# A change to a kernel

A Trainium2 kernel in raw Bass. Each change is traced through the code before it is run; then its result is given, and at the end why.

## The inputs

From the reference program:

~~~python
D_MODEL = 2048
BATCH = 1
SEQ = 512
DEPTH = 1
CHUNK = 64
Q_BLOCK = 128
FOX_HEADS = 8
FOX_HEAD_DIM = 128
GDN_HEADS = 8
GDN_HEAD_DIM = 128
GDN_CONV = 4
D_FF = 5632
FFN_CONV = 3
EPS = 1e-6
FOX_W = FOX_HEADS * FOX_HEAD_DIM
GDN_W = GDN_HEADS * GDN_HEAD_DIM
MIX_W = FOX_W + GDN_W
IN_SIZES = (3 * FOX_W, FOX_HEADS, 3 * GDN_W, GDN_HEADS, GDN_HEADS, GDN_W)
IN_COLS = 3 * FOX_W + FOX_HEADS + 4 * GDN_W + 2 * GDN_HEADS
kernel_name = "hybrid_fox_gdn_convffn_block"
_drawn_inputs = setup_inputs
def setup_inputs(seed: int = 0) -> dict:
    key = jax.random.key(seed)
    ks = jax.random.split(key, 24)
    f32 = jnp.float32
    def nrm(k, shape, s):
        return s * jax.random.normal(k, shape, f32)
    def gain(k, n):
        return 1.0 + 0.05 * jax.random.normal(k, (DEPTH, n), f32)
    dt = jnp.exp(jax.random.uniform(ks[10], (DEPTH, GDN_HEADS), f32,
                                    minval=math.log(1e-3), maxval=math.log(1e-1)))
    return {
        "x": nrm(ks[0], (BATCH, SEQ, D_MODEL), 1.0),
        "c": nrm(ks[1], (BATCH, D_MODEL), 1.0),
        "w_ada": nrm(ks[2], (DEPTH, D_MODEL, 6 * D_MODEL), D_MODEL ** -0.5),
        "b_ada": nrm(ks[3], (DEPTH, 6 * D_MODEL), 0.02),
        "norm_mix_pre": gain(ks[4], D_MODEL),
        "norm_mix_post": gain(ks[5], D_MODEL),
        "w_in": nrm(ks[6], (DEPTH, D_MODEL, IN_COLS), D_MODEL ** -0.5),
        "fox_forget_bias": jax.random.uniform(ks[7], (DEPTH, FOX_HEADS), f32, minval=1.0, maxval=5.0),
        "fox_out_norm": gain(ks[8], FOX_HEAD_DIM),
        "gdn_conv_w": nrm(ks[9], (DEPTH, GDN_CONV, 3 * GDN_W), GDN_CONV ** -0.5),
        "gdn_A_log": jnp.log(jax.random.uniform(ks[11], (DEPTH, GDN_HEADS), f32, minval=1.0, maxval=16.0)),
        "gdn_dt_bias": dt + jnp.log(-jnp.expm1(-dt)),
        "gdn_out_norm": gain(ks[12], GDN_HEAD_DIM),
        "w_out": nrm(ks[13], (DEPTH, MIX_W, D_MODEL), MIX_W ** -0.5),
        "norm_ffn_pre": gain(ks[14], D_MODEL),
        "norm_ffn_post": gain(ks[15], D_MODEL),
        "w_up": nrm(ks[16], (DEPTH, D_MODEL, 2 * D_FF), D_MODEL ** -0.5),
        "ffn_conv_w": nrm(ks[17], (DEPTH, FFN_CONV, 2 * D_FF), FFN_CONV ** -0.5),
        "ffn_conv_b": nrm(ks[18], (DEPTH, 2 * D_FF), 0.02),
        "w_down": nrm(ks[19], (DEPTH, D_FF, D_MODEL), D_FF ** -0.5),
    }
def setup_inputs(seed=0):
    import zlib
    import numpy as np
    out = dict(_drawn_inputs(seed))
    spreads = {}
    factors = {'gdn_out_norm': 3.521, 'ffn_conv_b': 5.917}
    for name, (base, spread) in spreads.items():
        noise = np.random.default_rng([zlib.crc32(name.encode()), seed]).standard_normal(out[name].shape)
        drawn = base * np.exp(spread * noise) if base else spread * noise
        out[name] = __import__('jax').numpy.asarray(drawn.astype(out[name].dtype))
    for name, factor in factors.items():
        out[name] = (out[name] * factor).astype(out[name].dtype)
    return out
~~~

## The kernel

This version passes the check below. Parts that the changes do not touch are left out, as marked.

~~~python
from contextlib import ExitStack
import numpy as np
import concourse.bass as bass
from concourse import mybir
F32 = mybir.dt.float32
F32R = mybir.dt.float32r
ACT = mybir.ActivationFunctionType
ALU = mybir.AluOpType
AX = mybir.AxisListType
P = 128
T = 512
D = 2048
KB = D // P
NH = 8
HD = 128
# ... lines 16 to 27 left out
NCK = T // CK
# ... lines 29 to 32 left out
U_GDN_A = 3
# ... lines 34 to 48 left out
V_MIXPOST, V_FFNPRE, V_FFNPOST = 352, 480, 608
class Idx:
    def __init__(self, base, stride=0, reg=None):
        if isinstance(reg, int):
            base, stride, reg = base + stride * reg, 0, None
        self.base, self.stride, self.reg = base, stride, reg
    def __add__(self, k):
        return Idx(self.base + k, self.stride, self.reg)
    def __mul__(self, k):
        return Idx(self.base * k, self.stride * k, self.reg)
    def __floordiv__(self, k):
        assert self.stride % k == 0
        return Idx(self.base // k, self.stride // k, self.reg)
    def __mod__(self, k):
        assert self.stride % k == 0
        return self.base % k
    @property
    def v(self):
        return self.base if self.reg is None or self.stride == 0 else self.reg * self.stride + self.base
class Chain:
    def __init__(self, eng, sem):
        self.eng, self.sem, self.at = eng, sem, Idx(0)
    def __call__(self, ins):
        self.at = self.at + 1
        ins.then_inc(self.sem, 1)
        self.eng.wait_ge(self.sem, self.at.v)
    def loop(self, reg, per):
        self.base, self.per = self.at.base, per
        self.at = Idx(self.base, per, reg)
    def end(self, times):
        got = self.at.base - self.base
        assert got == self.per, f"{self.sem}: the body counts {got}, not {self.per}"
        self.at = Idx(self.base + self.per * times)
# ... lines 82 to 87 left out
def build(nc, I, consts, out):
# ... lines 89 to 95 left out
    with ctx:
        def sb(name, cols, dt=F32, where=None):
            return (where or ctx).enter_context(nc.sbuf_tensor(name, [P, cols], dt))
        def sem(name):
            return ctx.enter_context(nc.semaphore(name))
# ... lines 101 to 108 left out
        vec = sb("vec", 768)
        mod = sb("mod", 96)
        cond = sb("cond", KB)
        s_mix, s_ffn, g_mix, g_ffn = (sb(n, KB) for n in ("s_mix", "s_ffn", "g_mix", "g_ffn"))
        idone = sb("idone", 2 * P)
        ident, ones = idone[:, 0:P], idone[:, P:2 * P]
        eps = sb("eps", 2)
        ph0 = ExitStack()
# ... lines 117 to 122 stand in the diff
        ph0.close()
# ... lines 124 to 126 left out
        ada_acc1 = sb("ada_acc1", 512, F32, ph1)
# ... lines 128 to 133 left out
        sq_t = sb("sq_t", T, F32, ph1)
        fin = [sb(f"fin{b}", T, F32, ph1) for b in range(2)]
        oT = sb("oT", 512, F32, ph1)
        st1 = sb("st1", 32, F32, ph1)
# ... lines 138 to 158 left out
        g_t = sb("g_t", T, F32, ph2d)
        v_t = sb("v_t", T, F32, ph2d)
# ... lines 161 to 164 left out
        acc = [ctx.enter_context(nc.psum_tensor(f"acc{b}", [P, T], F32)) for b in range(2)]
        nb = ctx.enter_context(nc.psum_tensor("nb", [P, T], F32))
        G = [ctx.enter_context(nc.psum_tensor(f"G{b}", [P, T], F32)) for b in range(5)]
# ... lines 168 to 175 left out
        POFF = [0, 128, 384, 768]
        def cs(c, n=P):
            return cst[:, c - 2 * P:c - 2 * P + n]
# ... lines 179 to 185 stand in the diff
            ks_done qs_done up_ready attn_ready lt_done x_ready upb_ready y_done ys_ready z_done
            xt_final xr_done vn_ready vnt_ready av_done kv_done s_decayed state_ready
            o_ready so_ready oss_ready orr_ready on_ready ot_done ot_evac y_stored
            fox_v_done fox_vt_ready fox_s_done fox_m_ready fox_p_ready fox_pt_done fox_pt_ready fox_pv_done
            y_early y_mid y_late g_late y_last y_mul y_hi y_split
            xb_in0 xb_in1 xb_t xb_ready sq_out ssum_ready nsum_done r_ready a_scaled x1_even x1_odd xsq_ready nsum2_done
# ... lines 192 to 198 stand in the diff
        step_in = [S["step_in0"], S["step_in1"]]
        ada_landed = [S[f"ada_landed{b}"] for b in range(4)]
# ... lines 201 to 226 left out
        def _(sp):
            def wait(s, count):
                sp.wait_ge(s, count.v)
            def load_unit(u, src, blocks=KB):
                if u.base >= 2:
                    wait(S["lo_ready"], u * 2 + -2)
                dst = raw[:, (u % 2) * 2048:(u % 2 + 1) * 2048].rearrange("p (k c) -> p k c", k=blocks)
                sp.dma_start(dst, src.rearrange("(k p) c -> p k c", p=P)).then_inc(raw_landed[u % 2], 16)
            def in_cols(col0, head):
                return w_in[:, bass.ds((head * P + col0).v, P)]
# ... lines 237 to 247 stand in the diff
            sp.dma_start(idone[:, :], consts[:, 0:2 * P]).then_inc(S["const_in"], 16)
            sp.dma_start(eps[:, :], consts[:, C_EPS:C_EPS + 2]).then_inc(S["const_in"], 16)
# ... lines 250 to 293 left out
            for g in range(2):
                first = U_STEP1 if g else U_STEP0
                load_unit(Idx(first), in_cols(0 if g else GDN_COL0, Idx(0 if g else GRP)))
                last = (U_GDN_A + 12 if g == 0 else U_STEP0 + 12) - 2
# ... lines 298 to 359 left out
            def out_loads(k):
                if k.base >= 2:
                    wait(S["xb_t"], k + -1)
                cols = bass.ds((k * P).v, P)
# ... lines 364 to 414 left out
        def _(pe):
            mm = nc.tensor.matmul
            def unit_matmuls(u, a, first=None):
                if a.base >= 2:
                    pe.wait_ge(S["acc_evac"], (a + -1).v)
                for half in range(2):
# ... lines 421 to 423 left out
                    for kk in range(8):
# ... lines 425 to 432 left out
                        last = mm(acc[u % 2][:, :], lo[:, c], xs(x_hi, k), start=False, stop=k == KB - 1)
# ... lines 434 to 436 left out
            def pair_matmuls(u, a, order, ready):
# ... lines 438 to 440 left out
                def block(v, k, at):
# ... lines 442 to 453 left out
                    last = mm(bank, lo[:, c], xs(x_hi, k), start=False, stop=at == KB - 1)
# ... lines 455 to 466 left out
            def run(stream, n):
                for _ in range(n):
                    next(stream)
            def per_head(out_, lhs, rhs):
                for h in range(GRP):
                    c = slice(h * P, (h + 1) * P)
                    last = mm(out_[:, c], lhs[:, c], rhs[:, c], start=True, stop=True)
                return last
            def turn(out_, in_):
                for h in range(GRP):
                    c = slice(h * P, (h + 1) * P)
# ... lines 478 to 498 stand in the diff
                mm(nb[:, :], ones, sq_t[:, :], start=True, stop=True).then_inc(S["ssq_done"], 1)
# ... lines 500 to 502 left out
            for b in range(4):
                pe.wait_ge(S["x_scaled"], b + 1)
                for k4 in range(4):
                    idx = 4 * b + k4
                    if idx >= 2:
                        pe.wait_ge(S["xn_ready"], idx - 1)
                    for j in range(4):
                        k = 4 * k4 + j
                        last = nc.tensor.transpose(G[2 + idx % 2][:, j * P:(j + 1) * P],
                                                   x_tok[:, b * D + k * P:b * D + (k + 1) * P], ident)
                    last.then_inc(S["xt_done"], 1)
                if b == 0:
                    pe.wait_ge(S["vecrows_in"], 11 * 16)
                    for r in range(1, 6):
                        last = nc.tensor.transpose(G[1][:, (r - 1) * P:r * P] if r < 5 else G[4][:, 0:P],
# ... lines 518 to 524 stand in the diff
                run(st, 24)
            st = unit_matmuls(Idx(2), Idx(2))
            run(st, 12)
            pe.wait_ge(S["acc_evac"], 1)
            turn(G[0], at_t).then_inc(S["fab_t"], 1)
            run(st, 14)
            pe.wait_ge(S["fab_lg"], 1)
            mm(G[1][:, 0:64], cs(C_INC), so_t[:, 0:64], start=True, stop=True)
            mm(G[1][:, 64:128], ones, so_t[:, 0:64], start=True, stop=True).then_inc(S["fab_cum"], 1)
            run(st, 22)
            pe.wait_ge(S["fab_dve"], 2)
            for c in range(NCK):
                last = nc.tensor.transpose(G[2][0:2 * NH, c * P:(c + 1) * P], so_t[:, 128 + c * 16:144 + c * 16], ident)
            last.then_inc(S["rows_t"], 1)
            with pe.Fori(0, 2) as i:
                for p in range(2):
                    hh = Idx(p, 2, i)
                    for j in range(3):
                        st = unit_matmuls(Idx(U_GDN_A + 3 * p + j, 6, i), Idx(U_GDN_A + 3 * p + j, 6, i))
# ... lines 544 to 548 left out
            def step(n, g, p, u, norms):
# ... lines 550 to 553 left out
                st = gen()
# ... lines 555 to 587 left out
                run(st, 8)
                pe.wait_ge(S["vn_ready"], (n + 1).v)
                per_head(G[1], at_t, vn_t).then_inc(S["av_done"], 1)
                run(st, 6)
                pe.wait_ge(S["vnt_ready"], (n + 1).v)
                per_head(G[2], kt_t, vnt_t).then_inc(S["kv_done"], 1)
# ... lines 594 to 605 stand in the diff
                        n = Idx(4 * g + p, 2, i)
                        step(n, g, p, Idx((U_STEP1 if g else U_STEP0) + 3 * p, 6, i),
                             None if g else (n + GRP) * 2)
                if g == 0:
                    run(unit_matmuls(Idx(U_GATE_C), Idx(U_GATE_C)), 48)
            def attend(m, p, streams):
# ... lines 612 to 616 left out
                st = gen()
# ... lines 618 to 630 left out
                for b in range(4):
                    pe.wait_ge(S["fox_p_ready"], (m * 4 + b + 1).v)
                    for j in range(b + 1):
                        last = nc.tensor.transpose(G[1 + b][:, j * P:(j + 1) * P],
# ... lines 635 to 639 left out
                for b in range(4):
                    for j in range(b + 1):
                        last = mm(G[0][:, b * P:(b + 1) * P], PT_t[:, POFF[b] + j * P:POFF[b] + (j + 1) * P],
                                  vtok_t[:, j * P:(j + 1) * P], start=j == 0, stop=j == b)
                last.then_inc(S["fox_pv_done"], 1)
                run(st, gaps[3])
                pe.wait_ge(S["on_ready"], (n + 1).v)
                turn(G[1], o_t).then_inc(S["ot_done"], 1)
                run(st, len(streams) * 48 - sum(gaps))
            for second in range(2):
                with pe.Fori(0, 2) as i:
                    for p in range(2):
# ... lines 652 to 665 stand in the diff
                    pe.wait_ge(S["xb_ready"], (k + -1).v)
                    pe.wait_ge(xb_in[p], ((k // 2 + 1) * 16).v)
                    turn(G[p], x_blk[p]).then_inc(S["xb_t"], 1)
                    run(unit_matmuls(k + U_OUT, k + U_OUT), 48)
            pe.wait_ge(S["ssum_ready"], KB + 1)
            mm(nb[:, :], ones, g_t[:, :], start=True, stop=True).then_inc(S["nsum_done"], 1)
            for k in range(KB):
                pe.wait_ge(S["xsq_ready"], k + 1)
                mm(G[0][:, :], ones, sqs[k % 2][:, :], start=k == 0, stop=k == KB - 1).then_inc(S["nsum2_done"], 1)
            def ffn(at):
# ... lines 676 to 679 left out
                for q in range(4):
                    for half in range(2):
# ... lines 682 to 684 left out
                        for kk in (2 * half, 2 * half + 1):
                            if q == 0:
                                pe.wait_ge(S["hidden_ready"], at(kk + 1, 4).v)
                            for dt in range(4):
# ... lines 689 to 693 left out
                                last = mm(G[dt][:, :], lo[:, c], xs(hid_hi, kk), start=False, stop=kk == 3)
# ... lines 695 to 710 left out
        def _(act):
# ... lines 712 to 741 left out
            def evac_gdn(u):
                act.wait_ge(S["piece_used"], (u * 2 + 2).v)
                A(pre[:, 3:], acc[u % 2][:, :], ACT.Copy).then_inc(S["acc_evac"], 1)
            def post_gdn(u, hh, j):
                act.wait_ge(S["conv_ready"], (hh * 3 + j + 1).v)
                if j < 2:
                    ch(A(act_t[:, :], act_t[:, :], ACT.Silu))
                    A(sq_t[:, :], act_t[:, :], ACT.Square).then_inc(S["sq_ready"], 1)
# ... lines 750 to 753 left out
                    store_fin(f, qkv_at(0, hh, 2))
# ... lines 755 to 765 stand in the diff
                act.dma_start(x_tok[:, b * D:(b + 1) * D], I["x"][0, b * P:(b + 1) * P, :]).then_inc(S[f"x_in{b}"], 16)
# ... lines 767 to 786 stand in the diff
                    act.wait_ge(S["mod_ready"], k // 4 + 1)
# ... lines 788 to 793 stand in the diff
            prep(Idx(5), after_pair=True)
            post_plain(Idx(1), ACT.Silu, gate_at(Idx(0)))
            act.wait_ge(S["fab_t"], 1)
            A(ta_t, G[0][:, :], ACT.Copy).then_inc(S["fab_k"], 1)
            act.wait_ge(S["cst_in"], 64)
            ch(A(hb[:, 24:32], hb[:, 16:24], ACT.Exp))
            act.wait_ge(S["fab_dve"], 1)
            ch(A(D_t[:, 128:192], D_t[:, 64:128], ACT.Exp, scale=-1.0))
            ch(A(D_t[:, 192:256], D_t[:, 128:192], ACT.Ln, bias=eps[:, 1:2]))
            A(D_t[:, 256:288].rearrange("p (c h) -> p c h", c=NCK),
              heads(ta_t)[:, :, 16:24], ACT.Exp, scale=-1.0).then_inc(S["fab_act"], 1)
# ... lines 805 to 807 left out
            A(Up_t[:, 0:96], D_t[:, 320:416], ACT.Exp).then_inc(S["fab_act"], 1)
# ... lines 809 to 814 left out
            ch(A(X_t[0:2 * NH, :], G[2][0:2 * NH, :], ACT.Copy))
            act.dma_start(rows_d[0:NH, :], X_t[0:NH, :]).then_inc(S["fab_stored"], 16)
            act.dma_start(rows_d[NH:2 * NH, :], X_t[NH:2 * NH, :]).then_inc(S["fab_stored"], 16)
# ... lines 818 to 824 stand in the diff
                        u = Idx(U_GDN_A + 3 * p + j, 6, i)
# ... lines 826 to 832 left out
                ch.end(2)
            prep(Idx(2 * U_GATE_B + 2))
            prep(Idx(2 * U_GATE_B + 3))
# ... lines 836 to 844 stand in the diff
                act.dma_start(dst[0], dst[1]).then_inc(S["y_stored"], 16)
            def step(n, g, p, c, u, hh):
                prep(u * 2 + 2)
                act.wait_ge(S["dif_ready"], (n + 1).v)
                A(D_t, D_t, ACT.Exp).then_inc(S["d_ready"], 1)
                act.wait_ge(S["tok_done"], (n + 1).v)
                A(kt_t, G[2][:, :], ACT.Copy)
                A(R_t, G[3][:, :], ACT.Copy).then_inc(S["tok_evac"], 1)
                prep(u * 2 + 3)
                for l in range(NL):
                    act.wait_ge(S["y_done"], (n * NL + l + 1).v)
                    A(Ys_t, G[2][:, :], ACT.Copy).then_inc(S["ys_ready"], 1)
# ... lines 857 to 882 left out
                act.wait_ge(S["y_stored"], ((n + 1) * 16).v)
            def evac(u, c, j, hh):
                if hh is not None:
                    evac_gdn(u + j)
                else:
# ... lines 888 to 894 stand in the diff
                    ch.end(2)
# ... lines 896 to 899 left out
            def attend(m, p, second, us):
# ... lines 901 to 903 left out
                A(vtok_t, G[0][:, :], ACT.Copy).then_inc(S["fox_vt_ready"], 1)
# ... lines 905 to 909 left out
                for b in range(4):
                    act.wait_ge(S["fox_pt_done"], (m * 4 + b + 1).v)
                    w_ = (b + 1) * P
                    A(PT_t[:, POFF[b]:POFF[b] + w_], G[1 + b][:, 0:w_], ACT.Copy).then_inc(S["fox_pt_ready"], 1)
# ... lines 914 to 923 left out
                if not second:
                    prep(us[0] * 2 + 7)
# ... lines 926 to 940 stand in the diff
            for at, kb in enumerate(Y_ORDER):
# ... lines 942 to 946 left out
                A(xs(x_hi, kb), y_at[kb], ACT.Copy).then_inc(S["y_hi"], 1)
            def out_post(k, a, used):
                act.wait_ge(S["piece_used"], used.v)
                act.wait_ge(S["ssum_ready"], (k + 1).v)
                A(sqs[0][:, :], acc[a][:, :], ACT.Square).then_inc(S["sq_out"], 1)
                A(accT[:, bass.ds((k * T).v, T)], acc[a][:, :], ACT.Copy).then_inc(S["acc_evac"], 1)
# ... lines 953 to 956 left out
            with act.Fori(0, KB // 2 - 1) as i:
                for p in range(2):
# ... lines 959 to 961 left out
                    prep(u * 2 + 3)
# ... lines 963 to 978 stand in the diff
                    A(xs(accT, k), xs(accT, k), ACT.Identity, bias=mod[:, 48 + k:49 + k]).then_inc(S["h2_sh"], 1)
                    act.wait_ge(S["h2_sh"], k // 2 + 1)
                    A(xs(x_hi, k), xs(accT, k), ACT.Copy).then_inc(S["h2_hi"], 1)
                else:
                    A(xs(x_hi, k), xs(accT, k), ACT.Identity, bias=mod[:, 48 + k:49 + k]).then_inc(S["h2_hi"], 1)
            def ffn(at, final):
                for j in range(GRP):
                    for val in range(2):
# ... lines 987 to 998 left out
                        else:
                            act.wait_ge(S["hidden_tmp"], at(j + 1, GRP).v)
                            A(xs(hid_hi, j), v_t[:, :], ACT.Copy).then_inc(S["hidden_hi"], 1)
# ... lines 1002 to 1010 left out
            for k in range(KB):
                act.wait_ge(S["acc_added"], FB // GRP * 16 - 15 + k)
                if k >= 2:
# ... lines 1014 to 1021 stand in the diff
                    act.wait_ge(out_stored[k % 2], 16 * (k // 2))
                A(o_tok[k % 2][:, :], G[k % 2][:, :], ACT.Copy).then_inc(S["out_evac"], 1)
# ... lines 1024 to 1036 stand in the diff
                pool.wait_ge(S["up_ready"], (n + 1).v)
                for l in range(NL):
                    if l >= 2:
                        pool.wait_ge(S["y_done"], (n * NL + (l - 1)).v)
                    TT(heads(Upb[l % 2]), heads(Up_t), mask(C_MU + P * (l + 1)), ALU.mult).then_inc(S["upb_ready"], 1)
                    if l == 1:
                        pool.wait_ge(S["qs_done"], (n + 1).v)
                        TT(heads(S_t), heads(S_t), over_free(sct[p][:, 16:20]), ALU.mult).then_inc(S["s_decayed"], 1)
                pool.wait_ge(S["vn_ready"], (n + 1).v)
                TT(heads(vnt_t), heads(vn_t), over_free(sct[p][:, 12:16]), ALU.mult).then_inc(S["vnt_ready"], 1)
# ... lines 1047 to 1077 left out
        def _(v):
            TT, TS, STT = nc.vector.tensor_tensor, nc.vector.tensor_scalar, nc.vector.scalar_tensor_tensor
# ... lines 1080 to 1087 left out
            def ada_add(sl, k4, tile, total):
                first = tile is adw0
                if first:
                    v.wait_ge(ada_landed[k4], ((sl + 1) * 16).v)
                else:
                    v.wait_ge(ada_in[k4 % 2], ((sl * 2 + (k4 // 2 + 1 - 16)) * 16).v)
                b = k4 if first else k4 % 2
                for kk in range(4):
                    k = 4 * k4 + kk
                    src = tile[:, b * 2048 + kk * 512:b * 2048 + (kk + 1) * 512]
                    if k == 0:
                        ch(TS(total[:, :], src, cond[:, 0:1], None, ALU.mult))
                    else:
# ... lines 1101 to 1107 stand in the diff
                v.wait_ge(S["ada_sum_done"], (done + 1).v)
                TT(mod[:, bass.ds((sl * 4).v, 4)], nb[:, at:at + 4], vec[:, bass.ds((sl * 4).v, 4)], ALU.add)\
                    .then_inc(S["ada_taken"], 1)
            def conv_gdn(u, hh, j):
                v.wait_ge(S["acc_evac"], (u + 1).v)
                ch(TS(act_t[:, :], pre[:, 3:3 + T], cw[:, 4 * j + 3:4 * j + 4], None, ALU.mult))
                for tap in (2, 1):
                    ch(STT(act_t[:, :], pre[:, tap:tap + T], cw[:, 4 * j + tap:4 * j + tap + 1], act_t[:, :], ALU.mult, ALU.add))
                STT(act_t[:, :], pre[:, 0:T], cw[:, 4 * j:4 * j + 1], act_t[:, :], ALU.mult, ALU.add)\
                    .then_inc(S["conv_ready"], 1)
                if j == 2:
                    v.wait_ge(S["conv_ready"], (hh * 3 + 3).v)
# ... lines 1120 to 1125 stand in the diff
                    .then_inc(S["mul_ready"], 1)
            def conv_weights(hh):
                src = vec[:, V_GCONV:V_GCONV + 96].rearrange("p (t q h) -> p q t h", t=CONV, q=3)
# ... lines 1129 to 1131 left out
            ch(nc.vector.memset(rstd0[:, :], 0.0))
# ... lines 1133 to 1147 stand in the diff
                v.wait_ge(S["ada_taken"], Idx(2, 2, i).v)
                ch(TS(s_mix[:, bass.ds(Idx(0, 4, i).v, 4)], mod[:, bass.ds(Idx(16, 4, i).v, 4)], 1.0, None, ALU.add))
                TT(s_mix[:, bass.ds(Idx(0, 4, i).v, 4)], s_mix[:, bass.ds(Idx(0, 4, i).v, 4)],
                   vec[:, bass.ds(Idx(V_MIXPRE, 4, i).v, 4)], ALU.mult).then_inc(S["mod_ready"], 1)
                ch.end(4)
            v.wait_ge(S["h_ready"], KB)
            nc.vector.memset(st1[:, 20:21], 0.0).then_inc(S["step_free"], 1)
            nc.vector.memset(st1[:, 21:22], 0.0).then_inc(S["step_free"], 1)
# ... lines 1156 to 1184 left out
            for c in range(1, NCK):
                for c2 in range(c):
                    ch(TT(rw[:, c, 0:8], rw[:, c, 0:8], Tt[:, c2, 0:8], ALU.add))
# ... lines 1188 to 1191 left out
            for kind, tile, at in ((0, D_t, 320), (1, D_t, 288), (2, Up_t, 0), (3, Up_t, 32), (4, Up_t, 64)):
                for g in range(2):
                    dst = BM_t[:, 80 * g:80 * g + 80].rearrange("p (c s) -> p c s", c=NCK)[:, :, 4 * kind:4 * kind + 4]
# ... lines 1195 to 1201 stand in the diff
                    for j in range(3):
# ... lines 1203 to 1208 left out
                ch.end(2)
            prep(Idx(2 * U_GATE_B + 2))
            prep(Idx(2 * U_GATE_B + 3))
            def finish_o(n):
                v.wait_ge(S["so_ready"], (n + 1).v)
# ... lines 1214 to 1219 stand in the diff
            def step(n, g, p, u, hh):
# ... lines 1221 to 1229 left out
                TT(Up_t, ta_t, D_t, ALU.mult).then_inc(S["up_ready"], 1)
# ... lines 1231 to 1279 left out
                TT(S_t, S_t, G[2][:, :], ALU.add).then_inc(S["state_ready"], 1)
# ... lines 1281 to 1285 left out
                ada_take(n + 8, n + 8)
                if hh is not None:
                    conv_gdn(u + 2, hh, 2)
# ... lines 1289 to 1295 stand in the diff
                    ch.end(2)
# ... lines 1297 to 1299 left out
            def attend(m, p, second, u):
# ... lines 1301 to 1318 left out
                TT(heads(o_t), heads(G[0][:, :]), over_free(st1[:, 16:20]), ALU.mult).then_inc(S["o_ready"], 1)
# ... lines 1320 to 1323 left out
                ada_add(m + 16, 2, adw1, ada_acc1)
                if not second:
                    prep(u * 2 + 5)
                ada_add(m + 16, 3, adw1, ada_acc1)
                if not second:
                    prep(u * 2 + 6)
# ... lines 1330 to 1345 stand in the diff
                    v.wait_ge(S["y_early"], 11 * 16)
# ... lines 1347 to 1350 left out
                TT(y_at[kb], y_at[kb], g_at[kb - NH], ALU.mult).then_inc(S["y_mul"], 1)
# ... lines 1352 to 1365 left out
            prep(Idx(2 * U_OUT + 4))
# ... lines 1367 to 1372 stand in the diff
                    u = k + U_OUT
                    prep(u * 2 + 2)
                    keep_x(k, p)
# ... lines 1376 to 1381 stand in the diff
                if k % 2 == 0:
                    v.wait_ge(S["a_scaled"], k + 1)
# ... lines 1384 to 1389 stand in the diff
                if k % 2:
                    v.wait_ge(S["h2_hi"], k)
                    STT(xs(x_lo, k - 1), xs(accT, k - 1), mod[:, 47 + k:48 + k], xs(x_hi, k - 1).bitcast(F32),
                        ALU.add, ALU.subtract).then_inc(h2_ready[0], 1)
            ch(nc.vector.memset(fpre[:, 0:2], 0.0))
            def ffn(at, final):
                taps = vec[:, V_FCONV:V_FCONV + 512].rearrange("p (r c) -> p r c", r=4)
# ... lines 1397 to 1399 left out
                for j in range(GRP):
                    for val in range(2):
# ... lines 1402 to 1409 left out
                        dst = (v_t if val else g_t)[:, :]
# ... lines 1411 to 1423 left out
                for q in range(4):
# ... lines 1425 to 1429 left out
                    for dt in range(4):
# ... lines 1431 to 1436 left out
                        TT(xs(accT, 4 * q + dt), xs(accT, 4 * q + dt), G[dt][:, :], ALU.add).then_inc(S["acc_added"], 1)
            with v.Fori(0, FB // GRP - 1) as i:
                ch.loop(i, 2 + 4 * (2 + 3))
                ffn(lambda b, s: Idx(b, s, i), False)
# ... lines 1441 to 1446 stand in the diff
                    v.wait_ge(S["fin_a"], k + 1)
                    TT(xs(accT, k), xs(accT, k), xs(x1T, k), ALU.add).then_inc(fin_x[0], 1)
# ... lines 1449 to 1479 left out
    return run(nc, [arrays], core_ids=[0]).results[0]["out"]
~~~

## The check

Each version is built for the chip and then run in the instruction-level simulator with its race detector on. The run must end, and the outputs must be finite and agree with the reference within bounds. A version can fail by a data race, a semaphore race, a deadlock, NaN or inf, wrong values, a read of memory that it has not written, or a refusal by the build. The simulator fills memory that was never written with NaN and refuses most reads of bytes that still belong to an earlier tile.

## Change 1, to the kernel above

~~~diff
--- before.py
+++ after.py
@@ -117,6 +117,7 @@
         x_tok = sb("x_tok", 4 * D, F32, ph0)
         adw0 = sb("adw0", 4 * 2048, F32, ph0)
         ada_acc0 = [sb(f"ada_acc0{b}", 512, F32, ph0) for b in range(2)]
+        ada_last = [sb(f"ada_last{b}", 512, F32, ph0) for b in range(2)]
         rows_in = sb("rows_in", 768, F32, ph0)
         rstd0 = sb("rstd0", 8, F32, ph0)
         junk0 = sb("junk0", D, F32, ph0)
@@ -179,7 +180,7 @@
         names = """raw_landed0 raw_landed1 fab_in hi_ready lo_ready piece_used acc_evac
             const_in modrows_in vecrows_in x_in0 x_in1 x_in2 x_in3 cleared vec_t vec_ready cond_ready x_scaled xt_done xn_ready
             ada_landed0 ada_landed1 ada_landed2 ada_landed3 ada_in0 ada_in1 ada_used ada_sum_done ada_taken
-            mod_ready h_tmp h_hi_done h_ready
+            x_rms x_rstd ada_scaled ada_last_ready mod_ready h_tmp h_hi_done h_ready
             cst_in fab_t fab_k fab_e1 fab_dve fab_act fab_lg fab_cum rows_t rows_ready scal_ready fab_stored
             conv_ready sq_ready ssq_done rs_ready mul_ready stored0 stored1
             step_in0 step_in1 step_free bm_ready dif_ready d_ready scores_done tok_done tok_evac
@@ -192,7 +193,7 @@
             r2_ready h2_tmp h2_sh h2_hi h2_even h2_odd acc_zero
             fconv_ready silu_ready hidden_tmp hidden_hi hidden_ready down_done acc_added
             osq_ready nsum3_done r3_ready fin_a fin_even fin_odd out_t out_evac out_stored0 out_stored1
-            dve_chain act_chain""".split()
+            dve_chain act_chain pool_chain""".split()
         S = {n: sem(n) for n in names}
         raw_landed = [S["raw_landed0"], S["raw_landed1"]]
         stored = [S["stored0"], S["stored1"]]
@@ -237,11 +238,11 @@
             def load_ada(sl, k4, tile, turn=None):
                 if turn is None:
                     b, landed_ = k4 % 2, ada_in[k4 % 2]
-                    wait(S["ada_used"], sl * 4 + (k4 - 17))
+                    wait(S["ada_used"], sl * 4 + (k4 - 9))
                 else:
                     b, landed_ = k4, ada_landed[k4]
                     if turn.base >= 1:
-                        wait(*((S["ada_used"], turn * 2 + (k4 - 1)) if k4 < 2 else (S["ada_sum_done"], turn)))
+                        wait(*((S["ada_used"], turn * 3 + (k4 - 2)) if k4 < 3 else (S["ada_last_ready"], turn)))
                 sp.dma_start(tile[:, b * 2048:(b + 1) * 2048].rearrange("p (k c) -> p k c", k=4),
                              w_ada[k4 * 512:(k4 + 1) * 512, bass.ds((sl * 512).v, 512)]
                              .rearrange("(k p) c -> p k c", p=P)).then_inc(landed_, 16)
@@ -478,21 +479,17 @@
                     last = nc.tensor.transpose(out_[:, c], in_[:, c], ident)
                 return last
             def ada_sum(sl, tile):
-                pe.wait_ge(S["ada_used"], (sl * 4 + (4 - 16)).v)
+                pe.wait_ge(S["ada_used"], (sl * 4 + (4 - 8)).v)
                 for c in range(4):
                     last = mm(nb[:, c:c + 1], tile[:, c * P:(c + 1) * P], ones[:, 0:1], start=True, stop=True)
                 last.then_inc(S["ada_sum_done"], 1)
             def ada_sum0(turn, tile, at):
-                for k4 in (2, 3):
-                    pe.wait_ge(ada_landed[k4], 16 * (turn + 1))
+                pe.wait_ge(S["ada_used"], 3 * turn + 3)
+                pe.wait_ge(S["ada_last_ready"], turn + 1)
                 for c in range(4):
-                    dst = nb[:, at + c:at + c + 1]
-                    for k in range(8, KB):
-                        col = (k // 4) * 2048 + (k % 4) * 512 + c * P
-                        mm(dst, adw0[:, col:col + P], cond[:, k:k + 1], start=k == 8, stop=False)
-                    if c == 0:
-                        pe.wait_ge(S["ada_used"], 2 * turn + 2)
-                    last = mm(dst, tile[:, c * P:(c + 1) * P], ones[:, 0:1], start=False, stop=True)
+                    dst, cols = nb[:, at + c:at + c + 1], slice(c * P, (c + 1) * P)
+                    mm(dst, tile[:, cols], ones[:, 0:1], start=True, stop=False)
+                    last = mm(dst, ada_last[turn % 2][:, cols], ones[:, 0:1], start=False, stop=True)
                 last.then_inc(S["ada_sum_done"], 1)
             def sum_squares(cc):
                 pe.wait_ge(S["sq_ready"], (cc + 1).v)
@@ -518,7 +515,6 @@
                                                    rows_in[:, r * P:(r + 1) * P], ident)
                     last.then_inc(S["vec_t"], 1)
             st = pair_matmuls(Idx(U_FAB), Idx(U_FAB), list(range(KB)), lambda at: pe.wait_ge(S["h_ready"], at + 1))
-            pe.wait_ge(S["cond_ready"], 1)
             for i in range(4):
                 for s_ in range(2):
                     ada_sum0(2 * i + s_, ada_acc0[s_][:, :], 4 * s_)
@@ -594,12 +590,11 @@
                 run(st, 4)
                 if norms is not None:
                     sum_squares(norms + 1)
-                run(st, 8)
+                run(st, 12)
                 pe.wait_ge(S["on_ready"], (n + 1).v)
                 turn(G[3], o_t).then_inc(S["ot_done"], 1)
+                ada_sum(n + 8, ada_acc1)
                 run(st, 6)
-                ada_sum(n + 8, ada_acc1)
-                run(st, 4)
             for g in range(2):
                 with pe.Fori(0, 2) as i:
                     for p in range(2):
@@ -652,14 +647,14 @@
                         m = Idx(4 * second + p, 2, i)
                         us = [Idx(U_FOXB + p, 2, i)] if second else [Idx(U_FOXA + 3 * p + j, 6, i) for j in range(3)]
                         attend(m, p, us)
-            pe.wait_ge(S["ada_taken"], 24)
-            ada_sum(Idx(23), ada_acc1)
             st = pair_matmuls(Idx(U_OUT), Idx(U_OUT), Y_ORDER, lambda at: pe.wait_ge(S["y_split"], at + 1))
-            run(st, 80)
+            run(st, 60)
             for k in range(2):
                 pe.wait_ge(xb_in[k], 16)
                 turn(G[k], x_blk[k]).then_inc(S["xb_t"], 1)
-            run(st, 16)
+            pe.wait_ge(S["ada_taken"], 24)
+            ada_sum(Idx(23), ada_acc1)
+            run(st, 36)
             with pe.Fori(0, KB // 2 - 1) as i:
                 for p in range(2):
                     k = Idx(2 + p, 2, i)
@@ -755,11 +750,15 @@
             def norm_gdn(hh, j):
                 cc = hh * 2 + j
                 act.wait_ge(S["ssq_done"], (cc + 1).v)
-                ch(A(sq_t[:, :], nb[:, :], ACT.Ln, bias=eps[:, 0:1]))
-                A(sq_t[:, :], sq_t[:, :], ACT.Exp, scale=-0.5).then_inc(S["rs_ready"], 1)
+                A(sq_t[:, :], nb[:, :], ACT.Sqrt, bias=eps[:, 0:1]).then_inc(S["rs_ready"], 1)
             def store_normed(u, hh, j):
                 act.wait_ge(S["mul_ready"], (hh * 2 + j + 1).v)
                 store_fin(u + -1, qkv_at(0, hh, j))
+            def ada_scale(turn):
+                act.wait_ge(ada_landed[3], 16 * (turn + 1))
+                for kk in range(4):
+                    rows = adw0[:, 6144 + kk * 512:6144 + (kk + 1) * 512]
+                    A(rows, rows, ACT.Copy, scale=cond[:, 12 + kk:13 + kk]).then_inc(S["ada_scaled"], 1)
             act.wait_ge(S["cleared"], 2)
             A(rstd0[:, 4:5], rstd0[:, 5:6], ACT.Copy).then_inc(S["ot_evac"], 1)
             for b in range(4):
@@ -767,20 +766,25 @@
             act.wait_ge(S["const_in"], 32)
             act.wait_ge(S["vec_ready"], 1)
             A(cond[:, :], vec[:, V_C:V_C + KB], ACT.Silu).then_inc(S["cond_ready"], 1)
+            act.wait_ge(S["cond_ready"], 1)
+            for b in range(4):
+                act.wait_ge(S[f"x_in{b}"], 16)
+                ch(A(junk0[:, :], x_tok[:, b * D:(b + 1) * D], ACT.Square, accum_out=rstd0[:, b:b + 1]))
+            A(rstd0[:, 0:4], rstd0[:, 0:4], ACT.Sqrt, scale=1.0 / D, bias=eps[:, 0:1]).then_inc(S["x_rms"], 1)
+            act.wait_ge(S["x_rstd"], 1)
             for b in range(4):
                 xb = x_tok[:, b * D:(b + 1) * D]
-                act.wait_ge(S[f"x_in{b}"], 16)
-                ch(A(junk0[:, :], xb, ACT.Square, accum_out=rstd0[:, b:b + 1]))
-                ch(A(rstd0[:, b:b + 1], rstd0[:, b:b + 1], ACT.Ln, scale=1.0 / D, bias=eps[:, 0:1]))
-                ch(A(rstd0[:, b:b + 1], rstd0[:, b:b + 1], ACT.Exp, scale=-0.5))
                 A(xb, xb, ACT.Copy, scale=rstd0[:, b:b + 1]).then_inc(S["x_scaled"], 1)
                 for k4 in range(4):
                     idx = 4 * b + k4
                     act.wait_ge(S["xt_done"], idx + 1)
                     A(xnT[:, :].rearrange("p (k t) -> p k t", k=KB)[:, 4 * k4:4 * k4 + 4, b * P:(b + 1) * P],
                       G[2 + idx % 2][:, :].rearrange("p (k t) -> p k t", k=4), ACT.Copy).then_inc(S["xn_ready"], 1)
+                if b == 1:
+                    ada_scale(0)
             for pc in range(4):
                 prep(Idx(pc))
+            ada_scale(1)
             act.wait_ge(S["xn_ready"], 16)
             for k in range(KB):
                 if k % 4 == 0:
@@ -788,6 +792,9 @@
                 A(xs(xnT, k), xs(xnT, k), ACT.Identity, scale=s_mix[:, k:k + 1], bias=mod[:, k:k + 1]).then_inc(S["h_tmp"], 1)
                 act.wait_ge(S["h_tmp"], k + 1)
                 A(xs(x_hi, k), xs(xnT, k), ACT.Copy).then_inc(S["h_hi_done"], 1)
+                if k % 4 == 3 and k < KB - 1:
+                    ada_scale(k // 2 + 1)
+                    ada_scale(k // 2 + 2)
             prep(Idx(4))
             act.wait_ge(S["piece_used"], 3)
             A(at_t, acc[0][:, :], ACT.Copy).then_inc(S["acc_evac"], 1)
@@ -818,7 +825,7 @@
             ch.loop(None, 0)
             ch.end(1)
             with act.Fori(0, 2) as i:
-                ch.loop(i, 10)
+                ch.loop(i, 6)
                 for p in range(2):
                     hh = Idx(p, 2, i)
                     for j in range(3):
@@ -836,9 +843,10 @@
             post_plain(Idx(U_GATE_B), ACT.Silu, gate_at(Idx(2)))
             def norm_o(n):
                 act.wait_ge(S["oss_ready"], (n + 1).v)
-                ch(A(st1[:, 4:8], st1[:, 0:4], ACT.Ln, scale=1.0 / HD, bias=eps[:, 0:1]))
-                A(st1[:, 4:8], st1[:, 4:8], ACT.Exp, scale=-0.5).then_inc(S["orr_ready"], 1)
+                A(st1[:, 4:8], st1[:, 0:4], ACT.Sqrt, scale=1.0 / HD, bias=eps[:, 0:1]).then_inc(S["orr_ready"], 1)
             def out_head(n, bank, gain, dst):
+                if n.base >= 8:
+                    act.wait_ge(S["y_stored"], (n * 16).v)
                 act.wait_ge(S["ot_done"], (n + 1).v)
                 A(oT[:, :], bank[:, :], ACT.Copy, scale=vec[:, gain:gain + 1]).then_inc(S["ot_evac"], 1)
                 act.wait_ge(S["ot_evac"], (n + 2).v)
@@ -888,7 +896,7 @@
                     post_plain(u + j, ACT.Copy, qkv_at(1, c, j))
             for g in range(2):
                 with act.Fori(0, 2) as i:
-                    ch.loop(i, 2 * (6 if g == 0 else 1))
+                    ch.loop(i, 2 * (3 if g == 0 else 0))
                     for p in range(2):
                         n, c = Idx(4 * g + p, 2, i), Idx(p, 2, i)
                         step(n, g, p, c, Idx((U_STEP1 if g else U_STEP0) + 3 * p, 6, i), None if g else c + GRP)
@@ -926,15 +934,12 @@
                     evac(us[0], m + GRP, 2, None)
                 else:
                     post_plain(us[0], ACT.Silu, gate_at(m))
-                act.wait_ge(S["y_stored"], ((n + 1) * 16).v)
             for second in range(2):
                 with act.Fori(0, 2) as i:
-                    ch.loop(i, 2)
                     for p in range(2):
                         m = Idx(4 * second + p, 2, i)
                         us = [Idx(U_FOXB + p, 2, i)] if second else [Idx(U_FOXA + 3 * p, 6, i)]
                         attend(m, p, second, us)
-                    ch.end(2)
             prep(Idx(2 * U_OUT + 2))
             prep(Idx(2 * U_OUT + 3))
             muls = 0
@@ -963,16 +968,14 @@
                     out_post(k, u % 2, u * 2 + 2)
             prep(Idx(2 * U_FFN + 2))
             act.wait_ge(S["nsum_done"], 1)
-            ch(A(v_t[:, :], nb[:, :], ACT.Ln, scale=1.0 / D, bias=eps[:, 0:1]))
-            A(v_t[:, :], v_t[:, :], ACT.Exp, scale=-0.5).then_inc(S["r_ready"], 1)
+            A(v_t[:, :], nb[:, :], ACT.Sqrt, scale=1.0 / D, bias=eps[:, 0:1]).then_inc(S["r_ready"], 1)
             for k in range(KB):
                 act.wait_ge(x1_ready[k % 2], k // 2 + 1)
                 if k >= 2:
                     act.wait_ge(S["nsum2_done"], k - 1)
                 A(sqs[k % 2][:, :], xs(x1T, k), ACT.Square).then_inc(S["xsq_ready"], 1)
             act.wait_ge(S["nsum2_done"], KB)
-            ch(A(g_t[:, :], G[0][:, :], ACT.Ln, scale=1.0 / D, bias=eps[:, 0:1]))
-            A(g_t[:, :], g_t[:, :], ACT.Exp, scale=-0.5).then_inc(S["r2_ready"], 1)
+            A(g_t[:, :], G[0][:, :], ACT.Sqrt, scale=1.0 / D, bias=eps[:, 0:1]).then_inc(S["r2_ready"], 1)
             for k in range(KB):
                 act.wait_ge(S["h2_tmp"], k + 1)
                 if k % 2:
@@ -1014,8 +1017,7 @@
                     act.wait_ge(S["nsum3_done"], k - 1)
                 A(osq[k % 2], xs(accT, k), ACT.Square).then_inc(S["osq_ready"], 1)
             act.wait_ge(S["nsum3_done"], KB)
-            ch(A(v_t[:, :], nb[:, :], ACT.Ln, scale=1.0 / D, bias=eps[:, 0:1]))
-            A(v_t[:, :], v_t[:, :], ACT.Exp, scale=-0.5).then_inc(S["r3_ready"], 1)
+            A(v_t[:, :], nb[:, :], ACT.Sqrt, scale=1.0 / D, bias=eps[:, 0:1]).then_inc(S["r3_ready"], 1)
             for k in range(KB):
                 act.wait_ge(S["out_t"], k + 1)
                 if k >= 2:
@@ -1024,13 +1026,28 @@
         @block.gpsimd
         def _(pool):
             TT = nc.gpsimd.tensor_tensor
+            ch = Chain(pool, S["pool_chain"])
+            def ada_last_sum(turn):
+                pool.wait_ge(S["ada_scaled"], 4 * turn + 4)
+                r = [adw0[:, 6144 + kk * 512:6144 + (kk + 1) * 512] for kk in range(4)]
+                dst = ada_last[turn % 2][:, :]
+                if turn >= 2:
+                    pool.wait_ge(S["ada_taken"], turn // 2 * 2)
+                ch(TT(dst, r[0], r[1], ALU.add))
+                ch(TT(dst, dst, r[2], ALU.add))
+                TT(dst, dst, r[3], ALU.add).then_inc(S["ada_last_ready"], 1)
+            ada_last_sum(0)
             for pc in range(4):
                 pool.wait_ge(S["hi_ready"], pc + 1)
                 TT(piece_at(w_lo, Idx(pc)), raw[:, pc * 1024:(pc + 1) * 1024], piece_at(w_hi, Idx(pc)).bitcast(F32),
                    ALU.subtract).then_inc(S["lo_ready"], 1)
+            ada_last_sum(1)
             for k in range(KB):
                 pool.wait_ge(S["h_hi_done"], k + 1)
                 TT(xs(x_lo, k), xs(xnT, k), xs(x_hi, k).bitcast(F32), ALU.subtract).then_inc(S["h_ready"], 1)
+                if k % 4 == 3 and k < KB - 1:
+                    ada_last_sum(k // 2 + 1)
+                    ada_last_sum(k // 2 + 2)
             def step(n, p):
                 pool.wait_ge(step_in[p], ((n // 2 + 1) * 80).v)
                 TT(heads(BM_t), mask(C_STR), over_free(sct[p][:, 4:8]), ALU.mult).then_inc(S["bm_ready"], 1)
@@ -1101,7 +1118,7 @@
                         ins = STT(total[:, :], src, cond[:, k:k + 1], total[:, :], ALU.mult, ALU.add)
                         if kk == 3:
                             ins.then_inc(S["ada_used"], 1)
-                            v.wait_ge(S["ada_used"], (sl * 2 + (k4 + 1) if first else sl * 4 + (k4 - 15)).v)
+                            v.wait_ge(S["ada_used"], (sl * 3 + (k4 + 1) if first else sl * 4 + (k4 - 7)).v)
                         else:
                             ch(ins)
             def ada_take(done, sl, at=0):
@@ -1120,6 +1137,7 @@
             def normed(u, hh, j):
                 f = u + -1
                 v.wait_ge(S["rs_ready"], (hh * 2 + j + 1).v)
+                ch(nc.vector.reciprocal(sq_t[:, :], sq_t[:, :]))
                 if f.base >= 2:
                     v.wait_ge(stored[f % 2], stores_before(f).v)
                 STT(fin[f % 2][:, :], act_t[:, :], 1.0 if j else QSCALE, sq_t[:, :], ALU.mult, ALU.mult)\
@@ -1133,15 +1151,17 @@
             nc.vector.memset(raw[:, 0:2048], 0.0).then_inc(S["cleared"], 1)
             v.wait_ge(S["vec_t"], 1)
             nc.vector.tensor_copy(vec[:, 0:P], G[0][:, 0:P]).then_inc(S["vec_ready"], 1)
+            v.wait_ge(S["x_rms"], 1)
+            nc.vector.reciprocal(rstd0[:, 0:4], rstd0[:, 0:4]).then_inc(S["x_rstd"], 1)
             v.wait_ge(S["vec_t"], 2)
             nc.vector.tensor_copy(vec[:, P:5 * P], G[1][:, :]).then_inc(S["vec_ready"], 1)
             nc.vector.tensor_copy(vec[:, 5 * P:6 * P], G[4][:, 0:P]).then_inc(S["vec_ready"], 1)
             v.wait_ge(S["vec_ready"], 3)
             v.wait_ge(S["cond_ready"], 1)
             with v.Fori(0, 4) as i:
-                ch.loop(i, 13)
+                ch.loop(i, 19)
                 for s_ in range(2):
-                    for k4 in range(2):
+                    for k4 in range(3):
                         ada_add(Idx(s_, 2, i), k4, adw0, ada_acc0[s_])
                 for s_ in range(2):
                     ada_take(Idx(1, 2, i), Idx(4 * s_, 1, i), 4 * s_)
@@ -1195,7 +1215,7 @@
                     ins = nc.vector.tensor_copy(dst, q32(tile, at)[:, :, 4 * g:4 * g + 4])
                     ch(ins) if (kind, g) != (4, 1) else ins.then_inc(S["fab_dve"], 1)
             with v.Fori(0, 2) as i:
-                ch.loop(i, 20)
+                ch.loop(i, 24)
                 for p in range(2):
                     hh = Idx(p, 2, i)
                     conv_weights(hh)
@@ -1214,6 +1234,7 @@
                 nc.vector.reduce_sum(st1[:, 0:4], heads(so_t), AX.X).then_inc(S["oss_ready"], 1)
             def norm_o(n):
                 v.wait_ge(S["orr_ready"], (n + 1).v)
+                ch(nc.vector.reciprocal(st1[:, 4:8], st1[:, 4:8]))
                 TT(heads(o_t), heads(o_t), over_free(st1[:, 4:8]), ALU.mult).then_inc(S["on_ready"], 1)
                 v.wait_ge(S["step_free"], (n + 2).v)
                 nc.vector.memset(st1[:, 20:21], 0.0).then_inc(S["step_free"], 1)
@@ -1289,7 +1310,7 @@
             for g in range(2):
                 nc.vector.memset(S_t, 0.0).then_inc(S["state_ready"], 1)
                 with v.Fori(0, 2) as i:
-                    ch.loop(i, 2 * (9 + 12 + (10 if g == 0 else 0)))
+                    ch.loop(i, 2 * (10 + 12 + (12 if g == 0 else 0)))
                     for p in range(2):
                         n, c = Idx(4 * g + p, 2, i), Idx(p, 2, i)
                         step(n, g, p, Idx((U_STEP1 if g else U_STEP0) + 3 * p, 6, i), None if g else c + GRP)
@@ -1330,16 +1351,11 @@
                     prep(u * 2 + 7)
             for second in range(2):
                 with v.Fori(0, 2) as i:
-                    ch.loop(i, 2 * 21)
+                    ch.loop(i, 2 * 22)
                     for p in range(2):
                         m = Idx(4 * second + p, 2, i)
                         attend(m, p, second, Idx(U_FOXB + p, 2, i) if second else Idx(U_FOXA + 3 * p, 6, i))
                     ch.end(2)
-            ada_take(Idx(24), Idx(23))
-            v.wait_ge(S["ada_taken"], 25)
-            ch(TT(g_mix[:, :], mod[:, 32:48], vec[:, V_MIXPOST:V_MIXPOST + KB], ALU.mult))
-            ch(STT(s_ffn[:, :], mod[:, 64:80], 1.0, vec[:, V_FFNPRE:V_FFNPRE + KB], ALU.add, ALU.mult))
-            ch(TT(g_ffn[:, :], mod[:, 80:96], vec[:, V_FFNPOST:V_FFNPOST + KB], ALU.mult))
             gated = [kb for kb in Y_ORDER if kb >= NH]
             def gate(kb):
                 if kb == NH:
@@ -1367,6 +1383,11 @@
             keep_x(Idx(0), 0)
             prep(Idx(2 * U_OUT + 5))
             keep_x(Idx(1), 1)
+            ada_take(Idx(24), Idx(23))
+            v.wait_ge(S["ada_taken"], 25)
+            ch(TT(g_mix[:, :], mod[:, 32:48], vec[:, V_MIXPOST:V_MIXPOST + KB], ALU.mult))
+            ch(STT(s_ffn[:, :], mod[:, 64:80], 1.0, vec[:, V_FFNPRE:V_FFNPRE + KB], ALU.add, ALU.mult))
+            ch(TT(g_ffn[:, :], mod[:, 80:96], vec[:, V_FFNPOST:V_FFNPOST + KB], ALU.mult))
             with v.Fori(0, KB // 2 - 1) as i:
                 for p in range(2):
                     k = Idx(2 + p, 2, i)
@@ -1376,6 +1397,7 @@
                     prep(u * 2 + 3)
             prep(Idx(2 * U_FFN + 2))
             v.wait_ge(S["r_ready"], 1)
+            ch(nc.vector.reciprocal(v_t[:, :], v_t[:, :]))
             v.wait_ge(S["xb_ready"], KB)
             for k in range(KB):
                 STT(xs(accT, k), xs(accT, k), g_mix[:, k:k + 1], v_t[:, :], ALU.mult, ALU.mult).then_inc(S["a_scaled"], 1)
@@ -1384,6 +1406,7 @@
                     TT(xs(x1T, k), xs(x1T, k), xs(accT, k), ALU.add).then_inc(x1_ready[0], 1)
             v.wait_ge(x1_ready[1], KB // 2)
             v.wait_ge(S["r2_ready"], 1)
+            ch(nc.vector.reciprocal(g_t[:, :], g_t[:, :]))
             for k in range(KB + 1):
                 if k < KB:
                     STT(xs(accT, k), xs(x1T, k), s_ffn[:, k:k + 1], g_t[:, :], ALU.mult, ALU.mult).then_inc(S["h2_tmp"], 1)
@@ -1441,6 +1464,7 @@
                 ch.end(FB // GRP - 1)
             ffn(lambda b, s: Idx(b + s * (FB // GRP - 1)), True)
             v.wait_ge(S["r3_ready"], 1)
+            ch(nc.vector.reciprocal(v_t[:, :], v_t[:, :]))
             for k in range(KB):
                 STT(xs(accT, k), xs(accT, k), g_ffn[:, k:k + 1], v_t[:, :], ALU.mult, ALU.mult).then_inc(S["fin_a"], 1)
                 if k % 2 == 0:
~~~

### Trace

1. The hunks in order:
- ph0 gains `ada_last0/1` (2 KiB per partition each).
- Five semaphores are added: `x_rms`, `x_rstd`, `ada_scaled`, `ada_last_ready`, `pool_chain`.
- `load_ada` gets new `ada_used` counts, and its k4=3 reload waits on `ada_last_ready`.
- PE: `ada_sum` count; `ada_sum0` uses only column sums; a `cond_ready` wait is dropped; `step` moves `ada_sum`; `ada_sum(23)` moves inside the U_OUT pair, and the `x_blk` turns move earlier within it.
- ACT: Ln/Exp become Sqrt; `ada_scale` is new; the x norms are regrouped; the `y_stored` wait moves into `out_head`; chain sizes change.
- Pool: `ada_last_sum`.
- DVE: third k4 per turn, reciprocals, chain sizes, `ada_take(24,23)` moved.

2. `ada_used` counts. Turn t now gives three increments, so eight turns give 24. `sl * 3 + (k4 + 1)`: turn 0 waits 1,2,3; turn 3 k4=2 waits 12; turn 7 k4=2 waits 24. Later `sl * 4 + (k4 - 7)`: sl=8, k4=0 waits 25. `ada_sum` at sl=8 waits 28, at 23 waits 88. `load_ada` at sl=8 waits 23 for k4=0 and 25 for k4=2, the use of k4=0 in that slot. First phase: turn 1 k4=0..2 waits 1,2,3, exactly turn 0's uses. All agree.

3. Who owns `adw0[:, 6144:8192]`? SP loads it; ACT waits `ada_landed[3]` at `16*(turn+1)`, scales four blocks in place and increments `ada_scaled`; Pool waits `4*turn+4`, adds, and its last add increments `ada_last_ready`. SP reloads for turn t after `ada_last_ready >= t`. The first two adds are chained, so every read has ended. `cond` is read on ACT after its own `cond_ready` wait.

4. Is `ada_last[turn%2]` overwritten while PE reads it? For turn 2 and 3 Pool waits `ada_taken >= 2`; for 6 and 7, `>= 6`. `ada_taken` follows `ada_sum_done`, whose increment rides on the last matmul. Both takes wait `2i+2`, so PE is not writing `nb` while DVE reads it. Turn 2's PE writes to `nb` follow `run(st, 24)`, which reads h for k=0..3, itself behind `mod_ready` 1 and `ada_taken` 2. The accumulation group per column is start then stop, one at a time; a later start clears bits, not data, by the Trainium skill on PSUM.

5. Can this handshake deadlock? ACT: scale(0) at b=1, preps 0..3, scale(1), h for k=0..3, then scale(2), scale(3), and so on to scale(6), scale(7) after k=11. Pool: sum(0), pieces 0..3, sum(1), h 0..3, sum(2), sum(3). For k=0, `mod_ready` 1 needs turns 0 and 1, both before it on ACT and Pool. Scale(3) needs the turn-3 load, which needs `ada_last_ready` 3, i.e. sum(2), which needs scale(2) and `ada_taken` 2: available. k=4 needs turns 2 and 3: done. k=12 needs 6 and 7: done after k=11. The relative order of SP's first unit loads and ada loads is left out; the printed lines give no cycle.

6. x norms. ACT squares four blocks (chained, so `junk0` reuse is ordered), Sqrt on `rstd0[:, 0:4]`, `x_rms`; DVE reciprocal, `x_rstd`; ACT scales. DVE's wait precedes its `vec_t` 2 wait, and PE reaches `vec_t` 2 only after `x_scaled` 1. `x_rms` needs just `vec_ready` 1 and the x loads, so no ring. `eps` is covered by `const_in` 32.

7. Chain constants. First DVE loop: 12 operations per turn, 3 on `ada_used`, so 9; two turns 18, plus one TS: 19. GDN loop: two reciprocals per head, 20 to 24. Step: 10+12 plus 12 for g=0. Attend 22. ACT: 10 minus four Ln is 6; step 6 to 3 (two norms and one `norm_o`), 1 to 0. A loop of zero gives got 0 = per 0. Attend on ACT loses its only count, and the loop calls go with it.

8. Reciprocals in place. `sq_t`: Sqrt increments `rs_ready`, DVE waits, reciprocates under `ch`, multiplies, `mul_ready`; ACT waits `mul_ready` in `store_normed`. `st1[:, 4:8]`, `v_t` (twice) and `g_t` follow the same shape with `orr_ready`, `r_ready`, `r3_ready`, `r2_ready`. The PE reader of `g_t` is done at `nsum_done`. Sqrt with positive eps bias is finite; its measured error, 58 ULP in the Trainium skill on ScalarE, is negligible.

9. Does the moved `ada_sum` in `step` meet ACT's read of `nb`? It still follows `on_ready` and `ada_used`. What lay between, `run(st, 6)`, sits in the last 18 of a 48-matmul unit, past the half boundary at 24, and totals stay 18. Whether the `norm_gdn` read precedes `on_ready` turns on left-out lines, yet the waits before `ada_sum` are the same two.

10. The `x_blk` turns now write G[0], G[1] after 60 matmuls (10 blocks) and without a preceding `ada_taken` wait. Is ACT still reading G[1] of the last head? `out_head` waits `ot_evac` n+2 on ACT before it proceeds to the `y_hi` copies, and the splits consume `x_hi`; even the first block therefore lies behind that evacuation. G[0]'s read on DVE precedes `o_ready`, and PE waited `on_ready`. Closed. Counts 60+36 = 96.

11. `ada_take(24, 23)` moves behind `keep_x`. PE issues `ada_sum(23)` on `ada_used` 88 and `ada_taken` 24, both from attend, so no ring. Later `nb` is rewritten by the nsum matmul, after PE waited `xb_ready` 14, which DVE's later `keep_x` supplies. `g_mix`, `s_ffn`, `g_ffn` are first read later on DVE.

12. `y_stored`. For n≥8 ACT waits `n*16` before writing `oT`: head 8 waits 128, head 15 waits 240; each prior store has finished. Steps keep the `(n+1)*16` wait. The final store is no longer awaited on ACT; ACT's later writes outside `x_hi`, `w_hi` and `fin` follow the whole `y_hi` loop, whose last block needs the reloaded last head. SP's waits for that reload are left out.

13. Forecast: no fault is found. `ada_last` is 4 KiB in ph0; ph1 reuse of that space depends on left-out lines. The riskiest new access is Pool's rewrite of `ada_last[turn%2]`, closed by `pool.wait_ge(S["ada_taken"], turn // 2 * 2)`. A pass is expected, with residual doubt about the unseen ph1 and `oT` reuse.

Verdict before the run: it passes the check (chance of passing: 77 in 100).

### Result

The version passed the check.

## Why change 1 passed

A near version failed with a data race:

~~~text
PsumBankConflict: PSUM bank conflict (core 0): Activation READ(nb) and the earlier PE WRITE(nb) both use PSUM bank 2, partitions 0-31, and nothing orders them: the earlier instruction is PE instruction #1172 and engine Activation is only synchronized with PE instructions through #1156.
Prior Instruction I-1894 :  PE Matmult out=[dt.float32@nb_set+3:[[512, 128], [1, 1]]] in=[dt.float32@idone_set+128:[[256, 128], [1, 1]], dt.float32@ada_acc1_set+384:[[512, 128], [1, 128]]] start_tensor_calc=True stop_tensor_calc=True tile_size=(128, 128) tile_position=(0, 0)  update:S[ada_sum_done]++1
[cut]
~~~

From that version to this one:

~~~diff
--- before.py
+++ after.py
@@ -592,7 +592,7 @@
                     sum_squares(norms + 1)
                 run(st, 12)
-                ada_sum(n + 8, ada_acc1)
                 pe.wait_ge(S["on_ready"], (n + 1).v)
                 turn(G[3], o_t).then_inc(S["ot_done"], 1)
+                ada_sum(n + 8, ada_acc1)
                 run(st, 6)
             for g in range(2):
~~~

The place most easily broken is PSUM tensor `nb`, which carries both the per-head sum of squares and the `ada_sum` columns. In `step`, `sum_squares(norms + 1)` writes `nb`, ACT reads it in `norm_gdn`, and `ada_sum(n + 8, ada_acc1)` writes `nb[:, 0:4]` again. PE's own order does not hold the second write behind ACT's read.

The passing version keeps `pe.wait_ge(S["on_ready"], (n + 1).v)` ahead of `ada_sum`. DVE gives `on_ready` only after ACT's `orr_ready`. The unchanged, left-out part of the step that puts ACT's `nb` read ahead of that is not printed; the race detector found no conflict in this version.

The near version issued `ada_sum` straight after `run(st, 12)`, before that wait. The message names PE #1172, a matmul on `ada_acc1_set+384` into `nb_set+3`, the last of four, against an ACT read synchronised only through #1156. The gap of 16 fits 12 streamed matmuls plus 4, so #1156 is likely the `ones` matmul on `sq_t`.

The rule comes from the message: two engines on PSUM bank 2, partitions 0-31, need an order. The Trainium skill on PSUM agrees, calling such an overlap a hardware error. A chip run is not run.

The trace in hindsight. The forecast was right. Step 9 decided it: it found `ada_sum` still behind `on_ready` and `ada_used`, and the near run shows that the first of these waits is the one that matters. It did not trace how `on_ready` covers ACT's read of `nb`, and step 13 named the rewrite of `ada_last` as the riskiest access instead. Steps 5, 9, 12 and 13 rested partly on left-out lines, and step 9's place within a 48-matmul unit was a guess. For the simulator, the pass settles step 5's SP order and the `oT` and ph1 reuse doubts of steps 12 and 13.

To carry over. When a PE write into a shared PSUM bank is moved among waits, check that a wait still standing before it follows the other engine's last read of that bank, not merely that its own inputs are ready.
